# A change to a kernel

A Trainium2 kernel in raw Bass. Each change is traced through the code before it is run; then its result is given, and at the end why.

## The inputs

From the reference program:

~~~python
D_MODEL = 1024
BATCH = 1
SEQ = 512
DEPTH = 2
CHUNK = 64
N_MEM = 256
ROPE_THETA = 10000.0
LN_EPS = 1e-5
POOL_GROUPS = 4
POOL_GROUP_DIM = 128
POOL_WINDOWS = (2, 4, 8, 16)
POOL_WIDTH = POOL_GROUPS * POOL_GROUP_DIM
ATT_HEADS = 8
ATT_HEAD_DIM = 64
ATT_WIDTH = ATT_HEADS * ATT_HEAD_DIM
IDX_HEADS = 8
IDX_HEAD_DIM = 64
TOPK_MAX = 256
Q_BLOCK = 128
MEM_HEADS = 4
MEM_HEAD_DIM = 128
MEM_WIDTH = MEM_HEADS * MEM_HEAD_DIM
N_BRANCH = 3
BRANCH_WIDTH = 512
IN_WIDTHS = (POOL_WIDTH, ATT_WIDTH, ATT_WIDTH, ATT_WIDTH, IDX_HEADS * IDX_HEAD_DIM,
             IDX_HEAD_DIM, IDX_HEADS, MEM_WIDTH, N_BRANCH * D_MODEL)
D_IN = sum(IN_WIDTHS)
N_EXPERTS = 16
N_GROUPS = 4
EXPERTS_PER_GROUP = N_EXPERTS // N_GROUPS
TOP_K_EXPERTS = 2
GROUP_SCORE_TOPK = 2
D_EXPERT = 512
MOE_BLOCK = 128
DN_ALPHA = (2 * DEPTH) ** 0.25
DN_BETA = (8 * DEPTH) ** -0.25
DEPTH_2 = 1
D_MIX = D_MODEL
GDN_HEADS = 4
GDN_HEAD_DIM = 128
GDN_WIDTH = GDN_HEADS * GDN_HEAD_DIM
CONV_WIDTH = 5
def setup_inputs(seed=0):
    out = dict(first_inputs(seed))
    for name, value in second_inputs(seed + 1).items():
        if name != "x":
            out[name + "_2"] = value
    return out
def setup_inputs(seed=0):
    import zlib
    import numpy as np
    out = dict(_drawn_inputs(seed))
    spreads = {}
    factors = {'b_in': 2.771,
     'pool_scale': 7.681,
     'ffn1_norm_2': 6.005,
     'mix_norm_2': 4.627,
     'gdn_norm_w_2': 7.745,
     'q_norm_w_2': 8.0,
     'k_norm_w_2': 8.0,
     'rel_bias_2': 3.894,
     'ffn2_norm_2': 7.851}
    for name, (base, spread) in spreads.items():
        noise = np.random.default_rng([zlib.crc32(name.encode()), seed]).standard_normal(out[name].shape)
        drawn = base * np.exp(spread * noise) if base else spread * noise
        out[name] = jnp.asarray(drawn.astype(out[name].dtype))
    for name, factor in factors.items():
        out[name] = (out[name] * factor).astype(out[name].dtype)
    return out
~~~

## The kernel

This version passes the check below. Parts that the changes do not touch are left out, as marked.

~~~python
import concourse.bass as bass
import concourse.mybir as mybir
from contextlib import ExitStack
F32 = mybir.dt.float32
I32 = mybir.dt.int32
U32 = mybir.dt.uint32
ACT = mybir.ActivationFunctionType
ALU = mybir.AluOpType
AX = mybir.AxisListType
P = 128
S = 512
D = 1024
KC = D // P
NT = S // P
DEPTH = 2
# ... lines 16 to 19 left out
N_EXP, GROUPS, PER_GROUP = 16, 4, 4
D_EXP = 512
MOE_BLOCK = 128
N_BLK = (2 * S + N_EXP * (MOE_BLOCK - 1)) // MOE_BLOCK
IN_OF = OUT_OF = N_BLK // 2
LAST = (N_BLK - 1) * MOE_BLOCK
assert N_BLK % 2 == 1
DN_ALPHA = (2 * DEPTH) ** 0.25
# ... lines 28 to 32 left out
GH = 4
# ... lines 34 to 68 left out
def two_blocks(nc, a, out):
    ctx = ExitStack()
    with ctx:
        def sb(name, cols, dt=F32, rows=P):
            return ctx.enter_context(nc.sbuf_tensor(name, [rows, cols], dt))
        def sem(name):
            return ctx.enter_context(nc.semaphore(name))
        cst = sb("cst", 6 * P)
        identity, ones, block_ones, rot, reverse, tri = (cst[:, c * P:(c + 1) * P] for c in range(6))
        cos_t, sin_t = sb("cos_t", S), sb("sin_t", S)
        ring = [sb(f"ring{s}", PAIR) for s in range(SLOTS)]
        xT = sb("xT", KC * S)
        xtok = sb("xtok", NT * D)
# ... lines 82 to 85 left out
        bias_p, bias_g = sb("bias_p", DEPTH * N_G), sb("bias_g", DEPTH * 24)
        pool_scale, pool_rec = sb("pool_scale", DEPTH * 4), sb("pool_rec", 4 * 16)
        w_router, r_bias = sb("w_router", KC * N_EXP), sb("r_bias", N_EXP)
        inv_freq, blk_iota = sb("inv_freq", 1), sb("blk_iota", N_BLK)
        before = sb("before", PER_GROUP * PER_GROUP)
# ... lines 91 to 94 left out
        ln_T = sb("ln_T", 2 * DEPTH * 2 * KC)
# ... lines 96 to 108 left out
        pb = [ctx.enter_context(nc.psum_tensor(f"pb{i}", [P, S], F32)) for i in range(8)]
        xs_dram = nc.dram_tensor("xs_dram", (N_BLK * MOE_BLOCK, D), F32).ap()
        ys_dram = nc.dram_tensor("ys_dram", (N_BLK * MOE_BLOCK, D), F32).ap()
        rel_dram = nc.dram_tensor("rel_dram", (HEADS, 1024), F32)
        def grp(t, g, n=1, w=S):
            if isinstance(g, int):
                return t[:, g * w:(g + n) * w]
            return t[:, bass.ds(g * w, n * w)]
        def cut(ap, n):
            return ap.rearrange("p (g n) -> p g n", n=n)
# ... lines 119 to 128 left out
        score, work = take(S), take(S)
# ... lines 130 to 140 left out
        yg = [[grp(big, 15, 2), grp(big, 17, 2)], [grp(big, 24, 2), grp(big, 26, 2)], xs, [sr[:, at_idx:at_idx + D], sr[:, at_idx + D:at_idx + 2 * D]]]
        sel = score
        last_sel, last_selT = lg[0], lg[2]
        rt = take(1024)
        rat = [0]
        def rtile(cols):
            rat[0] += cols
            return rt[:, rat[0] - cols:rat[0]]
        r_score, r_biased, r_rank, r_pick, r_t = (rtile(NT * N_EXP) for _ in range(5))
# ... lines 150 to 155 stand in the diff
        sq_sum = am[:, 0:S]
        primed = stat[:, 63:64]
        at[0] = HEADS * 896 + NT * S + 2 * S
        sgl = [take(S) for _ in range(3)]
        sq2 = [take(S) for _ in range(2)]
        rs = take(S)
        at[0] = 0
# ... lines 163 to 182 left out
        cat = xtok[:, :]
# ... lines 184 to 195 left out
        pool_in, pool_mixed, pool_done = sem("pool_in"), sem("pool_mixed"), sem("pool_done")
        adm_loaded, masks_ready, sparse_done = sem("adm_loaded"), sem("masks_ready"), sem("sparse_done")
        staged, idx_ready, idx_copied, idx_used = sem("staged"), sem("idx_ready"), sem("idx_copied"), sem("idx_used")
        lg_ready, lg_masked, exp_done, p_ready = sem("logits_ready"), sem("logits_masked"), sem("exp_done"), sem("p_ready")
        tr_ready, pT_ready, pv_ready, att_done = sem("p_transposed"), sem("pT_ready"), sem("pv_ready"), sem("att_done")
        merged_ready = sem("merged_ready")
        gate_ready, gate_free, br_ready, br_free = sem("gate_ready"), sem("gate_free"), sem("br_ready"), sem("br_free")
        mix_ready = sem("mix_ready")
        ln_loaded, var_ready, std_ready, shift_ready = sem("ln_loaded"), sem("var_ready"), sem("std_ready"), sem("shift_ready")
        normed, tok_done = sem("rows_normed"), sem("rows_scaled")
        xtr_ready, xT_ready = sem("xtr_ready"), sem("xT_ready")
        sc_ready, sig_ready, pick_ready, rank_ready, dest_ready, route_ready = (
            sem(n) for n in ("router_logits", "router_scores", "picks_ready", "ranks_ready", "dest_ready", "route_ready"))
        sel_ready = sem("first_block_picked")
        last_picked, last_turned, last_copied = sem("last_block_picked"), sem("last_block_turned"), sem("last_block_copied")
        last_summed, last_added = sem("last_block_summed"), sem("last_block_added")
        xs_scattered = sem("xs_scattered")
        xs_loaded = [sem(f"xs_loaded{s}") for s in range(2)]
        xs_tr, xsT_ready = sem("xs_transposed"), sem("xsT_ready")
        up_ready, sil_ready, hid_ready = sem("up_ready"), sem("sil_ready"), sem("hid_ready")
        ht_ready, hT_ready, y_ready, y_copied = sem("h_transposed"), sem("hT_ready"), sem("y_ready"), sem("y_copied")
# ... lines 217 to 239 left out
        ROPE_CONSTS = [(work.bitcast(I32), a["positions"].partition_broadcast(P)), (inv_freq[:, :], a["inv_freq"])]
        CONSTS = [
# ... lines 242 to 244 left out
            (blk_iota[:, :], a["blk_iota"]), (before[:, :], a["before"]), (ln_T[:, :], a["ln_T"]), (normw[:, :], a["normw"]),
# ... lines 246 to 251 left out
        def alone(eng):
            eng.sem_inc(passed, 1)
        block = ctx.enter_context(nc.Block())
        @block.sync
        def _(sp):
            sp.dma_start(memT, a["memT"]).then_inc(mem_loaded, 16)
            with sp.Fori(0, DEPTH) as l:
                with sp.Fori(0, LAYER_STREAM // SLOTS) as i:
                    for s in range(SLOTS):
                        sp.wait_ge(slot_free, l * LAYER_PAIRS + i * SLOTS + s + 1)
                        sp.dma_start(ring[s][:, :], a["w_layer"][bass.ds(l * LAYER_STREAM + i * SLOTS + s, 1)]
# ... lines 263 to 265 left out
                def expert_pairs(b, first, count, at, slot):
                    e = sp.value_load(blk_e[0:1, bass.ds(b, 1)], min_val=0, max_val=N_EXP - 1)
                    for j in range(count):
                        u = (slot + j) % SLOTS
                        sp.wait_ge(slot_free, l * LAYER_PAIRS + LAYER_STREAM + at + j + 1)
                        sp.dma_start(ring[u][:, :], a["w_moe"][bass.ds((l * N_EXP + e) * MOE_PAIRS + first + j, 1)]
# ... lines 272 to 280 left out
            with sp.Fori(0, TAIL_PAIRS // SLOTS) as i:
                for s in range(SLOTS):
                    sp.wait_ge(slot_free, DEPTH * LAYER_PAIRS + i * SLOTS + s + 1)
                    sp.dma_start(ring[s][:, :], a["w_tail"][bass.ds(i * SLOTS + s, 1)]
# ... lines 285 to 291 left out
        def _(pool):
            zero = lnw[:, 0:D]
            nc.gpsimd.memset(zero, 0.0).then_inc(zero_ready, 1)
            pool.wait_ge(x_loaded, 16)
            pool.dma_start(xtok[:, :], a["xtok"]).then_inc(xtok_loaded, 16)
            pool.wait_ge(zero_ready, 1)
            with pool.Fori(0, N_BLK) as b:
                pool.dma_start(xs_dram[bass.ds(b * MOE_BLOCK, MOE_BLOCK), :], zero).then_inc(xs_zeroed, 16)
            pool.dma_start(ys_dram[LAST:LAST + MOE_BLOCK, :], zero).then_inc(xs_zeroed, 16)
            for s in range(2):
                pool.dma_start(ys_dram[s * MOE_BLOCK:(s + 1) * MOE_BLOCK, :], zero).then_inc(y_stored[s], 16)
            def scale_rows(m):
                pool.wait_ge(ln_loaded, 16 * (m + 1))
                alone(pool)
                for t in range(NT):
                    pool.wait_ge(xtr_ready, m * NT + t + 1)
# ... lines 308 to 316 stand in the diff
                pool.dma_start(adm, a["adm"]).then_inc(adm_loaded, 16)
                pool.wait_ge(pool_done, l + 1)
                pool.dma_start(cut(pw_b, P), a["pool_w"][bass.ds(l * 4, 4)].rearrange("g c e -> c g e")).then_inc(pool_w_loaded, 16)
                pool.wait_ge(att_done, l * NT + NT)
                pool.dma_start(ln_par, a["ln_par"][bass.ds(2 * l, 1), :].rearrange("a n -> (a n)").partition_broadcast(P)).then_inc(ln_loaded, 16)
                scale_rows(2 * l)
                pool.wait_ge(xs_zeroed, 16 * (N_BLK + 1))
# ... lines 324 to 326 left out
                for k in range(2):
                    for t in range(NT):
                        pool.indirect_dma_start(
                            out=xs_dram, out_offset=bass.IndirectOffsetOnAxis(
                                ap=dest[:, k * NT + t:k * NT + t + 1].bitcast(U32), axis=0),
                            in_=grp(xtok, t, 1, D), in_offset=None).then_inc(xs_scattered, 16)
                pool.wait_ge(xs_scattered, l * 128 + 128)
                pool.dma_start(ln_par, a["ln_par"][bass.ds(2 * l + 1, 1), :].rearrange("a n -> (a n)").partition_broadcast(P)).then_inc(ln_loaded, 16)
                for s in (1, 0):
                    pool.dma_start(xs[s], xs_dram[(2 - s) * MOE_BLOCK:(3 - s) * MOE_BLOCK, :]).then_inc(xs_loaded[s], 16)
                def load_behind(b, s):
                    pool.wait_ge(xs_tr, l * N_BLK + b + 1)
                    alone(pool)
                    pool.dma_start(xs[s], xs_dram[bass.ds((b + 2) * MOE_BLOCK, MOE_BLOCK), :]).then_inc(xs_loaded[s], 16)
                def store_y(b, s):
                    pool.wait_ge(y_copied, 2 * (l * N_BLK + b + 1) + 1)
                    alone(pool)
                    pool.dma_start(ys_dram[bass.ds(b * MOE_BLOCK, MOE_BLOCK), :], ysb[s]).then_inc(y_stored[s], 16)
# ... lines 345 to 356 left out
                for t in range(NT):
                    for k in range(2):
                        pool.indirect_dma_start(
                            out=yg[t][k], out_offset=None, in_=ys_dram,
                            in_offset=bass.IndirectOffsetOnAxis(
# ... lines 362 to 364 left out
            pool.wait_ge(xT_ready, 4 * KC + 1)
# ... lines 366 to 370 left out
            pool.dma_start(cut(hank, 896), bass.AP(tensor=rel_dram, offset=0, ap=[[1, P], [1024, HEADS], [1, 896]])).then_inc(hank_loaded, 16)
# ... lines 372 to 374 left out
        def _(pe):
            mm = nc.tensor.matmul
            def pair(j, l=None, i=0, per=1):
                base = DEPTH * LAYER_USES if l is None else l * LAYER_USES
# ... lines 379 to 392 left out
            def transpose_tile(m, t):
                pe.wait_ge(normed, m * NT + t + 1)
                if t >= 2:
                    pe.wait_ge(xT_ready, m * KC + 2 * (t - 1) + 1)
                alone(pe)
                for k in range(KC):
                    last = nc.tensor.transpose(pb[2 * (t % 2) + k // 4][:, k % 4 * P:(k % 4 + 1) * P], xtok[:, t * D + k * P:t * D + (k + 1) * P], identity)
                last.then_inc(xtr_ready, 1)
            def heads(n0, count, logits, values, tr, buf_p, buf_pT):
                for step in range(count + 3):
# ... lines 403 to 411 left out
                        if h >= 2:
                            pe.wait_ge(pT_ready, n0 + h - 1)
                        for t in range(tr(h)):
                            last = nc.tensor.transpose(pb[2 + h % 2][:, t * P:(t + 1) * P], buf_p[h % 3][:, t * P:(t + 1) * P], identity)
                        last.then_inc(tr_ready, 1)
                    if step >= 3:
                        h = step - 3
                        pe.wait_ge(pT_ready, n0 + h + 1)
                        values(h, buf_pT[h % 2]).then_inc(pv_ready, 1)
            pe.sem_inc(slot_free, SLOTS - 1)
            for ahead in (xT_ready, y_copied, hid_ready, ht_ready, g_o, pool_done):
                pe.sem_inc(ahead, 1)
            pe.sem_inc(lin_free, 2)
            pe.sem_inc(gate_free, 2)
            pe.sem_inc(br_free, 2)
            pe.sem_inc(ff_free, 3)
            pe.sem_inc(dn_free, 2)
            pe.wait_ge(mem_loaded, 16)
            with pe.Fori(0, DEPTH) as l:
                pe.wait_ge(xT_ready, l * 2 * KC + 1)
                for j in range(4):
                    w = pair(j, l)
                    for u in range(2):
                        linear(w, u, memT, l * LIN_LAYER + 2 * j + u, u, N_MEM)
                pe.wait_ge(loaded, N_CONST)
                L0 = l * LIN_LAYER + MEM_GROUPS
                def rotate(n):
                    if n >= 4:
                        pe.wait_ge(rot_used, l * N_ROT + n - 3)
                        alone(pe)
                    mm(pb[2 + n % 4][:], rot, grp(big, ROT_GROUPS[n]), start=True, stop=True).then_inc(rot_ready, 1)
                pe.wait_ge(x_loaded, 16)
                for p in range(N_G):
                    linear(pair(4 + p // 2, l), p % 2, xT, L0 + p, p % 2)
                    if 2 <= p < 2 + ROT_IDX:
                        pe.wait_ge(lin_free, L0 + p - 2 + 1 + 2)
                        alone(pe)
                        rotate(p - 2)
                    if p == AT_MV:
                        for t in range(2):
                            for c in range(4):
                                last = nc.tensor.transpose(pb[6 + t][:, c * P:(c + 1) * P], mvf[:, c * N_MEM + t * P:c * N_MEM + (t + 1) * P], identity)
# ... lines 454 to 521 left out
                with pe.Fori(0, 3) as n:
                    for q in range(2):
                        for d in range(4):
# ... lines 525 to 529 left out
                            for k in range(KC):
                                last = mm(pb[2 + d % 2][:], unit(w, u6 % 2, k), grp(xT, k), start=(k == 0), stop=(k == KC - 1))
# ... lines 532 to 544 left out
                def route_tile(t):
                    pe.wait_ge(xT_ready, 2 * l * KC + 2 * (t + 1) + 1)
                    alone(pe)
                    for k in range(KC):
                        last = mm(pb[4][:, t * N_EXP:(t + 1) * N_EXP], xT[:, k * S + t * P:k * S + (t + 1) * P],
                                  w_router[:, k * N_EXP:(k + 1) * N_EXP], start=(k == 0), stop=(k == KC - 1))
                    return last
                pe.wait_ge(merged_ready, (l + 1) * 24)
                for n in range(2):
                    for j in range(2):
                        w = pair(35 + 2 * n + j, l)
                        for x in range(4 * NT):
                            t, k = (x // 4, x % 4) if j else (x % NT, x // NT)
                            last = mm(pb[4 * n + t][:], merged[:, (4 * j + k) * S + t * P:(4 * j + k) * S + (t + 1) * P],
                                      w[:, k * S:(k + 1) * S], start=(j == 0 and k == 0), stop=(j == 1 and k == 3))
                            if x == 0:
                                last.then_inc(slot_free, 1)
                            if j == 1 and k == 3:
                                last.then_inc(mix_ready, 1)
                                if n == 1 and t >= 1:
# ... lines 565 to 581 stand in the diff
                        last = nc.tensor.transpose(pb[4 + k // 4][:, k % 4 * P:(k % 4 + 1) * P], xs[s][:, k * P:(k + 1) * P], identity)
                    last.then_inc(xs_tr, 1)
                def up(b, s, j0, i=0, per=1):
                    pe.wait_ge(xsT_ready, l * N_BLK + b + 1)
                    for m in range(2):
                        for j in range(2):
                            w = pair(j0 + 2 * m + j, l, i, per)
# ... lines 589 to 612 left out
                for c in range(KC):
                    for t in range(NT):
                        last = mm(pb[4 + c // 4][:, c % 4 * P:(c % 4 + 1) * P], xtok[:, t * D + c * P:t * D + (c + 1) * P],
                                  sel[:, t * P:(t + 1) * P], start=(t == 0), stop=(t == NT - 1))
# ... lines 617 to 655 left out
            def rms(m):
                pe.wait_ge(sq_summed, m + 1)
                mm(pb[7][:], ones, sq_sum, start=True, stop=True).then_inc(ss_ready, 1)
            def feed_forward(n, j0):
# ... lines 660 to 680 left out
                with pe.Fori(0, 4) as i:
                    for g in range(2):
# ... lines 683 to 685 left out
                            u = 3 * g + c // KC
                            opens = c % KC == 0 and u % 2 == 0
                            if c == 0 or opens:
                                w = pair(j0 + FC + u // 2, None, i)
                            last = mm(pb[6 + g][:], unit(w, u % 2, c % KC), grp(big, c), start=(c == 0), stop=(c == FC - 1))
                            if opens:
                                last.then_inc(slot_free, 1)
                        last.then_inc(dn_ready, 1)
                pe.wait_ge(dn_free, (n + 1) * KC + 2)
            pe.wait_ge(xT_ready, 4 * KC + 1)
            rms(0)
            feed_forward(0, 0)
            rms(1)
            pe.wait_ge(rel_copied, 2)
            for g in range(N_H):
                linear(pair(34 + g // 2), g % 2, xns[1], DEPTH * LIN_LAYER + g, g % 2, norm=1 if g == 0 else None)
                c = g - 4
                if 0 <= c < N_NORM:
                    pe.wait_ge(nsq_ready, c + 1)
                    if c >= 4:
                        pe.wait_ge(nsum_used, c - 3)
                    mm(pb[2 + c % 4][:], ones if c < 8 else block_ones, nsq[c % 2], start=True, stop=True).then_inc(nsum_ready, 1)
            pe.wait_ge(lin_free, DEPTH * LIN_LAYER + N_H + 2)
# ... lines 709 to 719 left out
            for r in range(2):
                h2 = slice(r * CH, (r + 1) * CH)
                last = mm(cut(pb[1][h2, 0:NCH * GH], GH), gtri[h2, :], cut(ga[h2, :], UN)[:, :, r * GH:(r + 1) * GH], start=True, stop=True)
# ... lines 723 to 727 left out
            A0 = DEPTH * NT * ATT
            with pe.Fori(0, NT) as b:
                pe.wait_ge(staged, b + 1)
                def logits2(h, bank):
# ... lines 732 to 734 left out
                    return mm(bank[:], reverse, hank[:, bass.ds(h * 896 + (NT - 1) * P - b * P, S)], start=False, stop=True)
# ... lines 736 to 742 left out
            pe.wait_ge(att_done, DEPTH * NT + NT)
# ... lines 744 to 834 left out
            for h in range(GH):
                pe.wait_ge(o_sq, h + 1)
                mm(pb[2 + h][:], ones, sq2[h % 2], start=True, stop=True).then_inc(o_ss, 1)
# ... lines 838 to 853 left out
            pe.wait_ge(lin_free, DEPTH * LIN_LAYER + N_H + KC + 2)
# ... lines 855 to 858 left out
        def _(act):
# ... lines 860 to 878 left out
            def norm_rows(m):
                fn(primed, ones[:, 0:1], ACT.Sqrt)
                for t in range(NT + 1):
                    if t < NT:
                        x = grp(xtok, t, 1, D)
                        act.wait_ge(var_ready, m * NT + t + 1)
                        alone(act)
                        fn(ln_mv[:, 12 + t:13 + t], ln_mv[:, 8 + t:9 + t], ACT.Sqrt).then_inc(std_ready, 1)
                        act.wait_ge(shift_ready, m * NT + t + 1)
                        alone(act)
                        fn(x, x, ACT.Identity, scale=ln_mv[:, 8 + t:9 + t], bias=ln_mv[:, 16 + t:17 + t]).then_inc(normed, 1)
# ... lines 890 to 896 stand in the diff
                                last.then_inc(xT_ready, 1)
            for dst, src in ROPE_CONSTS:
                act.dma_start(dst, src).then_inc(rope_loaded, 16)
            for dst, src in CONSTS:
                act.dma_start(dst, src).then_inc(loaded, 16)
            act.wait_ge(w_loaded[0], 16)
            act.dma_start(xT[:, :], a["xT"]).then_inc(x_loaded, 16)
            act.wait_ge(rope_arg, 1)
            fn(sin_t[:, :], relu2[0], ACT.Sin)
            fn(cos_t[:, :], relu2[1], ACT.Sin).then_inc(rope_sin, 1)
            act.wait_ge(loaded, N_CONST)
            with act.Fori(0, DEPTH) as l:
# ... lines 909 to 915 left out
                for p in range(N_G):
                    act.wait_ge(lin_ready, L0 + p + 1)
                    fn(grp(big, ORDER[p]), pb[p % 2][:], ACT.Identity, bias=bias_p[:, bass.ds(l * N_G + ORDER[p], 1)]).then_inc(lin_free, 1)
# ... lines 919 to 942 left out
                for g in range(4):
                    act.wait_ge(pool_mixed, l * 4 + g + 1)
                    last = fn(grp(big, G_POOL + g), pb[4 + g][:], ACT.Copy, scale=pool_scale[:, bass.ds(l * 4 + g, 1)])
                last.then_inc(pool_done, 1)
                act.drain()
                def result(x):
                    b, h = divmod(x, ATT)
                    if h in (HEADS - 1, ATT - 1):
# ... lines 951 to 953 left out
                        fn(cut(grp(big, g, 4), S)[:, :, b * P:(b + 1) * P], cut(pb[bank][:], P), ACT.Copy).then_inc(done, 1)
                heads(l * NT * ATT, NT * ATT, lambda x: keys(x // ATT) if x % ATT < HEADS else N_MEM,
                      lg, pT, result)
                with act.Fori(0, 12) as i:
                    for u in range(2):
# ... lines 959 to 961 left out
                        fn(relu2[u], pb[2 + u][:], ACT.Sigmoid, bias=bias_g[:, bass.ds(c, 1)]).then_inc(gate_free, 1)
                norm_rows(2 * l)
                fn(primed, ones[:, 0:1], ACT.Sigmoid)
                act.wait_ge(sc_ready, l + 1)
                fn(r_score, pb[4][:, 0:NT * N_EXP], ACT.Sigmoid).then_inc(sig_ready, 1)
# ... lines 967 to 1004 left out
            def rms(m, source=None, n0=0):
                fn(primed, ones[:, 0:1], ACT.Sqrt)
                act.drain()
                for k in range(KC):
# ... lines 1009 to 1012 left out
                    fn(sq2[k % 2] if k else sq_sum, grp(xT, k), ACT.Square).then_inc(sq_ready, 1)
                act.wait_ge(rvar, m + 1)
                fn(rs, rs, ACT.Sqrt).then_inc(rstd, 1)
            def feed_forward(n):
                def half(f, s):
                    act.wait_ge(ff_ready, n * FC + f + 1)
                    fn(sgl[s], pb[s][:], ACT.Silu).then_inc(ff_silu, 1)
                with act.Fori(0, FC // 3) as i:
                    for s in range(3):
                        half(i * 3 + s, s)
                half(FC - 1, 0)
            act.wait_ge(xT_ready, 4 * KC + 1)
            rms(0)
            feed_forward(0)
            act.wait_ge(rel_ready, 1)
            for c in range(2):
                fn(rel_row[:, c * S:(c + 1) * S], pb[c][0:HEADS, :], ACT.Copy).then_inc(rel_copied, 1)
            rms(1, dn_free, 2)
            for g in range(N_H):
                act.wait_ge(lin_ready, DEPTH * LIN_LAYER + g + 1)
                fn(grp(big, g), pb[g % 2][:], ACT.Copy).then_inc(lin_free, 1)
                if g - 2 in CONV_GROUPS:
# ... lines 1035 to 1060 left out
            A0 = DEPTH * NT * ATT
            with act.Fori(0, NT) as b:
                fn(lnw_b, lnw[:, bass.ds(b * S, S)], ACT.Copy)
                fn(cut(q2_b, P), cut(grp(big, H_SQ, 4), S)[:, :, bass.ds(b * P, P)], ACT.Copy).then_inc(staged, 1)
# ... lines 1065 to 1067 left out
                fn(cut(cat[:, 4 * S:8 * S], S)[:, :, bass.ds(b * P, P)], cut(pb[4][:], P), ACT.Copy).then_inc(att_done, 1)
            def back(n):
                return (NCH - 1) * CH - n * CH
            def place(n, r):
                at = n * CH if r == 0 else back(n)
                return slice(at, at + CH) if isinstance(at, int) else bass.ds(at, CH)
            def stage(n):
                for dst, g in ((ks, H_K), (qs, H_Q), (vs, H_V)):
                    for r in range(2):
                        last = fn(cut(dst, CH)[:, r * GH:(r + 1) * GH, :], cut(grp(big, g, 4), S)[:, :, place(n, r)], ACT.Copy)
                last.then_inc(g_staged, 1)
            def exps(n, par):
# ... lines 1080 to 1082 left out
                fn(gl[:, 0:GH].unsqueeze(2), cut(pb[4][:], CH)[:, 0:GH, CH - 1:CH], ACT.Copy)
                fn(gl[:, GH:UN].unsqueeze(2), cut(pb[4][:], CH)[:, GH:UN, 0:1], ACT.Copy)
# ... lines 1085 to 1091 left out
            def chunk(n, par, more):
# ... lines 1093 to 1111 left out
                fn(cut(of, S)[:, :, place(n, 0)], cut(pb[6][:, 0:LW], CH), ACT.Copy)
                fn(cut(ob, S)[:, :, place(n, 1)], cut(pb[7][:, 0:LW], CH), ACT.Copy).then_inc(g_o, 1)
# ... lines 1114 to 1129 left out
            rms(2, lin_free, DEPTH * LIN_LAYER + N_H + 2)
# ... lines 1131 to 1133 left out
        def _(dve):
# ... lines 1135 to 1151 left out
            def row_stats(t, c):
                v.bn_stats(ln_st[:, t * 12 + c * 6:t * 12 + (c + 1) * 6], xtok[:, t * D + c * S:t * D + (c + 1) * S])
            def row_norm(m, t):
                dve.drain()
                v.bn_aggr(ln_mv[:, 2 * t:2 * t + 2], ln_st[:, t * 12:(t + 1) * 12])
                dve.drain()
                r = ln_mv[:, 8 + t:9 + t]
                v.tensor_scalar(r, ln_mv[:, 2 * t + 1:2 * t + 2], LN_EPS, None, ALU.add).then_inc(var_ready, 1)
                dve.wait_ge(std_ready, m * NT + t + 1)
                alone(dve)
# ... lines 1162 to 1167 stand in the diff
            v.tensor_copy(ang, work.bitcast(I32))
            dve.drain()
            v.tensor_scalar(ang, ang, inv_freq[:, 0:1], None, ALU.mult)
            dve.drain()
            for c in range(2):
                v.tensor_scalar(turns, ang, 1.0 / TWO_PI, 0.25 * c, ALU.mult, ALU.add)
                dve.drain()
# ... lines 1175 to 1189 left out
            with dve.Fori(0, DEPTH) as l:
# ... lines 1191 to 1204 left out
                for b in range(1, NT):
                    w = keys(b)
                    admb, sc, wk = adm[:, b * S:b * S + w], score[:, 0:w], work[:, 0:w]
# ... lines 1208 to 1229 left out
                for g in range(4):
# ... lines 1231 to 1240 left out
                    v.tensor_tensor(work[:, 0:16], src[:, 0:16], x[:, 0:16], ALU.subtract)
                    v.scalar_tensor_tensor(out=x[:, 16:S], in0=src[:, 16:S], scalar=1.0 / w, in1=x[:, 16:S], op0=ALU.mult, op1=ALU.subtract)
                    dve.drain()
                    v.tensor_copy(x[:, 0:16], work[:, 0:16]).then_inc(pool_in, 1)
# ... lines 1245 to 1270 left out
                for n in range(2):
                    for t in range(NT):
                        dve.wait_ge(mix_ready, l * 2 * NT + n * NT + t + 1)
                        alone(dve)
                        x = xtok[:, t * D + n * S:t * D + (n + 1) * S]
                        v.scalar_tensor_tensor(out=x, in0=x, scalar=DN_ALPHA, in1=pb[4 * n + t][:], op0=ALU.mult, op1=ALU.add)
                        dve.drain()
# ... lines 1278 to 1283 stand in the diff
                dve.drain()
                def ranks(rank, val, sets, c):
                    n4 = [P, sets, PER_GROUP, PER_GROUP]
                    cmp = lambda t: t[:, 0:sets * 16].rearrange("p (s x y) -> p s x y", x=PER_GROUP, y=PER_GROUP)
                    one, other = val.unsqueeze(3).to_broadcast(n4), val.unsqueeze(2).to_broadcast(n4)
                    v.tensor_tensor(cmp(c[0]), other, one, ALU.is_gt)
                    v.tensor_tensor(cmp(c[1]), other, one, ALU.is_equal)
                    dve.drain()
                    v.tensor_tensor(cut(c[1][:, 0:sets * 16], 16), cut(c[1][:, 0:sets * 16], 16), before[:, :].unsqueeze(1).to_broadcast([P, sets, 16]), ALU.mult)
# ... lines 1293 to 1295 left out
                    v.tensor_reduce(rank, c[0][:, 0:sets * 16].rearrange("p (s x) -> p s x", x=PER_GROUP), AX.X, ALU.add)
                    dve.drain()
                ranks(r_rank, r4(r_biased), NT * GROUPS, r_cmp)
                v.tensor_scalar(r_pick, r_rank, 2.0, None, ALU.is_lt)
                dve.drain()
                v.tensor_tensor(r_t, r_pick, r_biased, ALU.mult)
                dve.drain()
                v.tensor_reduce(r_gsum, r4(r_t), AX.X, ALU.add)
                dve.drain()
                ranks(r_grank, cut(r_gsum, GROUPS), NT, r_cmp)
                v.tensor_scalar(r_gsum, r_grank, 0.0, None, ALU.is_equal)
                dve.drain()
                best = r_gsum.unsqueeze(2).to_broadcast([P, NT * GROUPS, PER_GROUP])
                v.tensor_tensor(r4(r_pick), r4(r_pick), best, ALU.mult).then_inc(pick_ready, 1)
                for k in range(2):
                    v.tensor_scalar(r_one[k], r_rank, float(k), None, ALU.is_equal)
                dve.drain()
# ... lines 1313 to 1334 stand in the diff
                dve.drain()
                for k in range(2):
                    v.tensor_reduce(r_dest[:, k * NT:(k + 1) * NT], cut(r_u[k], N_EXP), AX.X, ALU.add)
                dve.drain()
                v.tensor_copy(dest[:, :], r_dest).then_inc(dest_ready, 1)
                ends = cut(r_cmp[1][:, 0:N_BLK * N_EXP], N_EXP)
                v.tensor_tensor(ends, blk_iota[:, :].unsqueeze(2).to_broadcast([P, N_BLK, N_EXP]), r_end.unsqueeze(1).to_broadcast([P, N_BLK, N_EXP]), ALU.is_ge)
                dve.drain()
                v.tensor_reduce(r_blk, ends, AX.X, ALU.add)
                dve.drain()
                v.tensor_scalar(r_blk, r_blk, float(N_EXP - 1), None, ALU.min)
                dve.drain()
# ... lines 1347 to 1353 stand in the diff
                v.tensor_tensor(r_t, r_pick, r_score, ALU.mult)
                for k in range(2):
                    v.tensor_tensor(r_u[k], r_one[k], r_score, ALU.mult)
                dve.drain()
                v.tensor_reduce(r_sum, cut(r_t, N_EXP), AX.X, ALU.add)
                for k in range(2):
                    v.tensor_reduce(gate2[:, k * NT:(k + 1) * NT], cut(r_u[k], N_EXP), AX.X, ALU.add)
                dve.drain()
                v.reciprocal(r_sum, r_sum)
                dve.drain()
                for k in range(2):
                    v.tensor_tensor(gate2[:, k * NT:(k + 1) * NT], gate2[:, k * NT:(k + 1) * NT], r_sum, ALU.mult)
                v.tensor_scalar(r_last, r_dest, float(LAST), None, ALU.subtract)
                dve.drain()
# ... lines 1368 to 1374 stand in the diff
                dve.drain()
                v.tensor_tensor(last_sel, last_sel, lg[1], ALU.add).then_inc(last_picked, 1)
                v.tensor_scalar(r_last, r_last, 0.0, None, ALU.is_lt)
                dve.drain()
                v.tensor_tensor(gate2[:, :], gate2[:, :], r_last, ALU.mult)
                dve.drain()
                dve.wait_ge(xs_tr, l * N_BLK + 1)
# ... lines 1382 to 1384 left out
                for t in range(NT):
                    x = grp(xtok, t, 1, D)
# ... lines 1387 to 1392 left out
                def copy_y(b, s, use):
                    dve.wait_ge(y_ready, l * N_BLK + b + 1)
                    dve.wait_ge(y_stored[s], 16 * (l * OUT_OF + use) + 16)
                    v.tensor_copy(ysb[s][:, S:D], pb[3][:]).then_inc(y_copied, 1)
# ... lines 1397 to 1401 left out
                def add_gathered(t):
                    dve.wait_ge(y_back[t], 32 * l + 32)
                    x = grp(xtok, t, 1, D)
# ... lines 1405 to 1416 left out
                for t in range(NT):
                    dve.wait_ge(last_summed, l * NT + t + 1)
                    alone(dve)
                    for c in range(2):
                        x = xtok[:, t * D + c * S:t * D + (c + 1) * S]
                        last = v.tensor_tensor(x, x, pb[4 + 2 * (t % 2) + c][:], ALU.add)
                    last.then_inc(last_added, 1)
                    dve.drain()
# ... lines 1425 to 1430 stand in the diff
                    dve.drain()
                    v.tensor_tensor(sq_sum, sq_sum, sq2[k % 2], ALU.add).then_inc(sq_summed if k == KC - 1 else sq_used, 1)
            def rms(m):
                dve.wait_ge(ss_ready, m + 1)
                v.tensor_scalar(rs, pb[7][:], 1.0 / D, EPS, ALU.mult, ALU.add).then_inc(rvar, 1)
                dve.wait_ge(rstd, m + 1)
                v.reciprocal(rs, rs)
                dve.drain()
                for k in range(KC):
                    v.scalar_tensor_tensor(out=grp(xns[m], k), in0=grp(xT, k), scalar=normw[:, m * KC + k:m * KC + k + 1], in1=rs, op0=ALU.mult, op1=ALU.mult).then_inc(xn_ready, 1)
            def feed_forward(n):
# ... lines 1442 to 1448 left out
                for d in range(KC):
                    dve.wait_ge(dn_ready, n * KC + d + 1)
                    x = grp(xT, d)
# ... lines 1452 to 1455 left out
            dve.wait_ge(xT_ready, 4 * KC + 1)
# ... lines 1457 to 1459 left out
            dve.wait_ge(tok_done, 2 * DEPTH + 1)
# ... lines 1461 to 1463 left out
            def convolve(g):
                c = CONV_GROUPS.index(g)
                x, y = grp(big, g), ctmp[c % 2]
                dve.wait_ge(lin_free, DEPTH * LIN_LAYER + g + 1 + 2)
# ... lines 1468 to 1507 left out
            av = cut(ab[:, :], 16)
            v.tensor_copy(cut(gbeta[0:CH, :], GH), av[0:CH, :, UN:UN + GH])
            for n in range(NCH):
                v.tensor_copy(gbeta[CH:P, n * GH:(n + 1) * GH], av[CH:P, NCH - 1 - n, UN + GH:2 * UN])
            v.tensor_tensor(av[:, :, 0:UN], av[:, :, 0:UN], dtb[:, :].unsqueeze(1).to_broadcast([P, NCH, UN]), ALU.add)
# ... lines 1513 to 1515 left out
            v.tensor_tensor(cut(ga[:, :], UN), av[:, :, 0:UN], av[:, :, UN:16], ALU.max).then_inc(ab_ready, 1)
            dve.wait_ge(sp_ready, 1)
            v.scalar_tensor_tensor(out=cut(ga[:, :], UN), in0=av[:, :, 0:UN], scalar=0.0, in1=cut(ga[:, :], UN), op0=ALU.max, op1=ALU.add)
            v.tensor_scalar(alog[:, :], alog[:, :], -1.0, None, ALU.mult)
            dve.drain()
            v.tensor_tensor(cut(ga[:, :], UN), cut(ga[:, :], UN), alog[:, :].unsqueeze(1).to_broadcast([P, NCH, UN]), ALU.mult).then_inc(g_ready, 1)
            dve.wait_ge(gc_ready, 1)
            for r in range(2):
                v.tensor_copy(cut(half_ones[:, r * P:(r + 1) * P], CH), block_ones[:, r * CH:(r + 1) * CH].unsqueeze(1).to_broadcast([P, 2, CH]))
# ... lines 1525 to 1529 left out
            A0 = DEPTH * NT * ATT
# ... lines 1531 to 1537 left out
            dve.wait_ge(att_done, DEPTH * NT + NT)
# ... lines 1539 to 1542 left out
            def ident(heads):
                return id_pair[:, :].unsqueeze(1).to_broadcast([P, heads, CH])
            def over(t, n, w=GH):
                return t.unsqueeze(2).to_broadcast([P, w, n])
            def diagonals(n):
                v.tensor_copy(gs[:, :], gg[:, bass.ds(n * GH, GH)])
                v.tensor_copy(bs[:, :], gbeta[:, bass.ds(n * GH, GH)])
                dve.drain()
                v.tensor_tensor(cut(dg, CH), ident(GH), over(gs[:, :], CH), ALU.mult)
                v.tensor_tensor(cut(db, CH), ident(GH), over(bs[:, :], CH), ALU.mult).then_inc(g_diag, 1)
            def prepare_chunk(n, par, first):
# ... lines 1554 to 1556 left out
                own = cut(pb[5][:, 0:LW], CH)
                v.tensor_copy(gend[0:CH, :].unsqueeze(2), own[0:CH, :, CH - 1:CH])
                v.tensor_copy(gend[CH:P, :].unsqueeze(2), own[CH:P, :, 0:1])
                v.tensor_tensor(cut(dT, CH), own, over(gs[:, :], CH), ALU.subtract)
# ... lines 1561 to 1564 left out
                v.tensor_tensor(cut(vB, P), cut(pb[3][:], P), over(bs[:, :], P), ALU.mult)
# ... lines 1566 to 1571 left out
                v.tensor_tensor(cut(kdec[par], P), cut(pb[2][:], P), over(dfac[:, :], P), ALU.mult).then_inc(g_kv_used, 1)
# ... lines 1573 to 1583 left out
                v.tensor_tensor(cut(Mm, CH), ident(GH), cut(lbT, CH), ALU.subtract).then_inc(g_mats, 1)
            def half(t, g, c0=0):
                return t[:, c0 + g * LW // 2:c0 + (g + 1) * LW // 2]
            def first_level(n):
                for g in range(2):
                    dve.wait_ge(g_up, n * LEVELS * 2 + g + 1)
                    alone(dve)
                    v.tensor_tensor(cut(half(Tm, g), CH), ident(GH // 2), cut(half(pb[4 + g], g), CH), ALU.subtract)
                    v.tensor_tensor(half(lbT, g), half(lT, g), half(msk, g, LW), ALU.mult).then_inc(g_tm, 1)
            def chunk(n, par, left):
                with dve.Fori(0, LEVELS - 2) as q:
                    dve.drain()
                    for g in range(2):
# ... lines 1597 to 1599 left out
                        v.tensor_tensor(half(lbT, g), half(lT, g), msk[:, bass.ds((q + 2) * LW + g * (LW // 2), LW // 2)], ALU.mult)
# ... lines 1601 to 1612 left out
                v.tensor_tensor(cut(st[1 - par], P), cut(st[par], P), over(egl[par][:, :], P, UN), ALU.mult)
# ... lines 1614 to 1644 left out
            for d in range(KC):
                dve.wait_ge(lin_ready, DEPTH * LIN_LAYER + N_H + d + 1)
                x = grp(xT, d)
# ... lines 1648 to 1662 left out
def _constants():
# ... lines 1664 to 1670 left out
    cst = np.stack([np.eye(P), np.ones((P, P)), i[:, None] // 64 == i // 64, rot, np.eye(P)[::-1], i[:, None] < i], 1)
# ... lines 1672 to 1692 left out
def _layout(a):
# ... lines 1694 to 1711 left out
    out["xT"], out["xtok"] = by_feature(x), x.reshape(NT, P, D).transpose(1, 0, 2).reshape(P, NT * D)
    out["memT"], out["positions"] = by_feature(a["mem"][0]), a["positions"][0]
    layers, bp, bg = [], [], []
    for l in range(DEPTH):
# ... lines 1716 to 1730 left out
    out["w_moe"] = np.stack([
        m for l in range(DEPTH) for e in range(N_EXP)
# ... lines 1733 to 1746 left out
    out["pool_w"] = a["pool_w"].reshape(DEPTH * 4, P, P)
    out["pool_scale"] = a["pool_scale"].reshape(DEPTH * 4, P).T
    out["w_router"], out["router_bias"] = unit(a["w_router"]), a["router_bias"]
    out["ln_par"] = np.stack([cat([a[f"ln{n}_g"][l], a[f"ln{n}_b"][l]]) for l in range(DEPTH) for n in (1, 2)])
    out["ln_T"] = cat([a[f"ln{n}_{x}"][l].reshape(KC, P).T for l in range(DEPTH) for n in (1, 2) for x in "gb"], 1)
# ... lines 1752 to 1758 left out
def kernel(**inputs):
# ... lines 1760 to 1770 left out
    return got.reshape(P, KC, S).transpose(2, 1, 0).reshape(1, S, D)
~~~

## The check

Each version is built for the chip and then run in the instruction-level simulator with its race detector on. The run must end, and the outputs must be finite and agree with the reference within bounds. A version can fail by a data race, a semaphore race, a deadlock, NaN or inf, wrong values, a read of memory that it has not written, or a refusal by the build. The simulator fills memory that was never written with NaN and refuses most reads of bytes that still belong to an earlier tile.

## Change 1, to the kernel above

~~~diff
--- before.py
+++ after.py
@@ -150,6 +150,7 @@
         r_one, r_u = [rtile(NT * N_EXP) for _ in range(2)], [rtile(NT * N_EXP) for _ in range(2)]
         r_gsum, r_grank, r_nblk, r_end = (rtile(N_EXP) for _ in range(4))
         r_cmp = tmp
+        r_pre = rtile(NT * N_EXP)
         r_sum, r_dest, r_last, r_blk = rtile(NT), rtile(2 * NT), rtile(2 * NT), rtile(N_BLK)
         assert rat[0] <= 1024 and max(NT * GROUPS * PER_GROUP ** 2, N_BLK * N_EXP) <= S
         xns = [sr[:, 0:KC * S], xtok[:, :], xtok[:, :], xtok[:, :]]
@@ -308,9 +309,7 @@
                     alone(pool)
                     x = grp(xtok, t, 1, D)
                     nc.gpsimd.tensor_tensor(x, x, ln_par[:, 0:D], ALU.mult)
-                pool.drain()
-                for t in range(NT):
-                    x = grp(xtok, t, 1, D)
+                    pool.drain()
                     last = nc.gpsimd.tensor_tensor(x, x, ln_par[:, D:2 * D], ALU.add)
                 last.then_inc(tok_done, 1)
             with pool.Fori(0, DEPTH) as l:
@@ -565,17 +564,13 @@
                                     transpose_tile(2 * l, t - 1)
                                 if n == 1 and t >= 2:
                                     route_tile(t - 2)
+                transpose_tile(2 * l, NT - 1)
                 route_tile(NT - 2)
-                transpose_tile(2 * l, NT - 1)
+                mm(pb[7][:, 0:P], ones, tri, start=True, stop=True)
                 route_tile(NT - 1).then_inc(sc_ready, 1)
                 pe.wait_ge(pick_ready, l + 1)
-                for t in range(NT):
-                    for u in range(t + 1):
-                        last = mm(pb[1][:, t * N_EXP:(t + 1) * N_EXP], tri if u == t else ones,
-                                  r_pick[:, u * N_EXP:(u + 1) * N_EXP], start=(u == 0), stop=(u == t))
-                for t in range(NT):
-                    mm(pb[2][:, 0:N_EXP], ones, r_pick[:, t * N_EXP:(t + 1) * N_EXP], start=(t == 0), stop=(t == NT - 1))
-                mm(pb[2][:, P:2 * P], ones, tri, start=True, stop=True).then_inc(rank_ready, 1)
+                mm(pb[2][:, 0:NT * N_EXP], ones, r_pick, start=True, stop=True)
+                mm(pb[1][:, 0:NT * N_EXP], tri, r_pick, start=True, stop=True).then_inc(rank_ready, 1)
                 def transpose_xs(s, use):
                     pe.wait_ge(xs_loaded[s], 16 * (l * IN_OF + use + 1))
                     for k in range(KC):
@@ -890,7 +885,7 @@
                     if t >= 1:
                         act.wait_ge(xtr_ready, m * NT + t)
                         alone(act)
-                        for k in range(KC):
+                        for k in range(KC if t < NT else KC // 2):
                             last = fn(xT[:, k * S + (t - 1) * P:k * S + t * P], pb[2 * ((t - 1) % 2) + k // 4][:, k % 4 * P:(k % 4 + 1) * P],
                                       ACT.Identity, scale=ln_T[:, bass.ds(m * 2 * KC + k, 1)], bias=ln_T[:, bass.ds(m * 2 * KC + KC + k, 1)])
                             if k % 4 == 3:
@@ -1162,6 +1157,14 @@
                 v.reciprocal(r, ln_mv[:, 12 + t:13 + t])
                 dve.drain()
                 v.tensor_scalar(ln_mv[:, 16 + t:17 + t], ln_mv[:, 2 * t:2 * t + 1], r, -1.0, ALU.mult, ALU.mult).then_inc(shift_ready, 1)
+            def last_half(m):
+                t = NT - 1
+                dve.wait_ge(xtr_ready, m * NT + NT)
+                alone(dve)
+                for k in range(KC // 2, KC):
+                    last = v.tensor_scalar(xT[:, k * S + t * P:k * S + (t + 1) * P], pb[2 * (t % 2) + k // 4][:, k % 4 * P:(k % 4 + 1) * P],
+                                           ln_T[:, bass.ds(m * 2 * KC + k, 1)], ln_T[:, bass.ds(m * 2 * KC + KC + k, 1)], ALU.mult, ALU.add)
+                last.then_inc(xT_ready, 1)
             dve.sem_inc(tok_done, 1)
             dve.wait_ge(rope_loaded, 16 * len(ROPE_CONSTS))
             ang, turns = score, lg[0]
@@ -1278,6 +1281,7 @@
                         row_stats(t, n)
                         if n == 1:
                             row_norm(2 * l, t)
+                last_half(2 * l)
                 dve.wait_ge(sig_ready, l + 1)
                 r4 = lambda t: t.rearrange("p (t g e) -> p (t g) e", t=NT, e=PER_GROUP)
                 v.tensor_tensor(cut(r_biased, N_EXP), cut(r_score, N_EXP), r_bias[:, :].unsqueeze(1).to_broadcast([P, NT, N_EXP]), ALU.add)
@@ -1313,22 +1317,30 @@
                 for k in range(2):
                     v.tensor_tensor(r4(r_one[k]), r4(r_one[k]), best, ALU.mult)
                 dve.wait_ge(rank_ready, l + 1)
-                v.tensor_scalar(r_end, pb[2][:, 0:N_EXP], 1.0 / MOE_BLOCK, None, ALU.mult)
+                tile_sums = cut(pb[2][:, 0:NT * N_EXP], N_EXP)
+                v.tensor_reduce(r_end, tile_sums.rearrange("p t e -> p e t"), AX.X, ALU.add)
+                v.memset(r_pre[:, 0:N_EXP], 0.0)
+                v.tensor_copy(r_pre[:, N_EXP:2 * N_EXP], pb[2][:, 0:N_EXP])
+                dve.drain()
+                v.tensor_scalar(r_end, r_end, 1.0 / MOE_BLOCK, None, ALU.mult)
+                v.tensor_tensor(r_pre[:, 2 * N_EXP:3 * N_EXP], r_pre[:, N_EXP:2 * N_EXP], pb[2][:, N_EXP:2 * N_EXP], ALU.add)
                 dve.drain()
                 full = S // MOE_BLOCK
                 some = cut(r_cmp[0][:, 0:N_EXP * full], full)
                 v.tensor_tensor(some, r_end.unsqueeze(2).to_broadcast([P, N_EXP, full]), blk_iota[:, 0:full].unsqueeze(1).to_broadcast([P, N_EXP, full]), ALU.is_gt)
                 v.memset(r_grank, 1.0)
+                v.tensor_tensor(r_pre[:, 3 * N_EXP:], r_pre[:, 2 * N_EXP:3 * N_EXP], pb[2][:, 2 * N_EXP:3 * N_EXP], ALU.add)
                 dve.drain()
                 v.tensor_reduce(r_nblk, some, AX.X, ALU.add)
                 dve.drain()
+                v.tensor_tensor(r_pre, pb[1][:, 0:NT * N_EXP], r_pre, ALU.add)
                 v.tensor_tensor_scan(r_end, r_grank, r_nblk, 0.0, op0=ALU.mult, op1=ALU.add)
                 dve.drain()
                 v.tensor_tensor(r_nblk, r_end, r_nblk, ALU.subtract)
                 dve.drain()
                 v.tensor_scalar(r_nblk, r_nblk, float(MOE_BLOCK), None, ALU.mult)
                 dve.drain()
-                v.tensor_tensor(cut(r_t, N_EXP), cut(pb[1][:, 0:NT * N_EXP], N_EXP), r_nblk.unsqueeze(1).to_broadcast([P, NT, N_EXP]), ALU.add)
+                v.tensor_tensor(cut(r_t, N_EXP), cut(r_pre, N_EXP), r_nblk.unsqueeze(1).to_broadcast([P, NT, N_EXP]), ALU.add)
                 dve.drain()
                 for k in range(2):
                     v.tensor_tensor(r_u[k], r_one[k], r_t, ALU.mult)
@@ -1347,7 +1359,7 @@
                 v.tensor_copy(blk_e[:, :], r_blk).then_inc(route_ready, 1)
                 n3 = [P, NT, MOE_BLOCK]
                 for k in range(2):
-                    v.tensor_tensor(cut(work if k else sel, MOE_BLOCK), pb[2][:, P:P + MOE_BLOCK].unsqueeze(1).to_broadcast(n3),
+                    v.tensor_tensor(cut(work if k else sel, MOE_BLOCK), pb[7][:, 0:MOE_BLOCK].unsqueeze(1).to_broadcast(n3),
                                     r_dest[:, k * NT:(k + 1) * NT].unsqueeze(2).to_broadcast(n3), ALU.is_equal)
                 dve.drain()
                 v.tensor_tensor(sel, sel, work, ALU.add).then_inc(sel_ready, 1)
@@ -1368,7 +1380,7 @@
                 picked = [cut(last_sel, MOE_BLOCK), cut(lg[1], MOE_BLOCK)]
                 over = lambda t, k: t[:, k * NT:(k + 1) * NT].unsqueeze(2).to_broadcast(n3)
                 for k in range(2):
-                    v.tensor_tensor(picked[k], pb[2][:, P:P + MOE_BLOCK].unsqueeze(1).to_broadcast(n3), over(r_last, k), ALU.is_equal)
+                    v.tensor_tensor(picked[k], pb[7][:, 0:MOE_BLOCK].unsqueeze(1).to_broadcast(n3), over(r_last, k), ALU.is_equal)
                 dve.drain()
                 for k in range(2):
                     v.tensor_tensor(picked[k], picked[k], over(gate2, k), ALU.mult)
@@ -1425,6 +1437,7 @@
                     for c in range(2):
                         row_stats(t, c)
                     row_norm(2 * l + 1, t)
+                last_half(2 * l + 1)
             def add_square(m, k):
                 if k:
                     dve.wait_ge(sq_ready, m * KC + k + 1)
~~~

### Trace

1. The hunks in order.
 - `r_pre = rtile(NT * N_EXP)`: 64 more columns of `rt`.
 - `scale_rows`: the drain and the add move into the tile loop, on `xtok`.
 - PE: `transpose_tile(2 * l, NT - 1)` now precedes `route_tile(NT - 2)`. `ones @ tri` goes to bank 7. Tile totals go to `pb[2]` and in-tile ranks to `pb[1]`.
 - ACT `norm_rows`: tile 3 is copied only for k 0..3.
 - DVE gets `last_half`: tile 3, k 4..7, bank 3 to `xT`, one `xT_ready`. It is called for m = 2l and m = 2l+1.
 - DVE ranks: `r_pre` prefixes.
 - DVE `sel` and `picked` read `pb[7]` instead of `pb[2]`.

2. Space in `rt`. N_BLK = 3056 // 128 = 23. Columns: 5*64 + 4*64 + 4*16 + 64 + 4 + 8 + 8 + 23 = 747, below 1024. The `r_cmp` assertion is unchanged. Space holds.

3. `scale_rows`. For t = 0 the Pool waits `xtr_ready` m*4+1, multiplies, drains, then adds on the same x. For t = 3 the same holds, and `last` is the add of tile 3 with `tok_done`. Each add follows a drain after its own multiply. Both operations touch tile t only after PE has transposed it. The count of `tok_done` stays one per call.

4. Ranks. Can the new sums give the old numbers? Formerly `pb[1]` of tile t held tri times tile t plus ones times tiles u < t. Now `pb[1]` holds tri times each tile, and `pb[2]` the total of each. `r_pre` slices: 0 is zero, 1 is total 0, 2 is slice 1 plus total 1, 3 is slice 2 plus total 2. Slice 2 is written after the drain behind slice 1. Slice 3 follows the next drain. The add of `pb[1]` comes after two more drains. Every slice is written before it is read. `r_end` is the reduce over t of the four totals, scaled after a drain. Each DVE operation has one PSUM input. The output is 64 columns in one bank. Values match.

5. Banks 1 and 2 before the rank matmuls. PE waits `pick_ready`, which DVE gives after `sig_ready`. ACT gives that after all of `norm_rows`, so its reads of banks 1 and 2 are over. DVE's own read of bank 3 precedes the picks.

6. Bank 7. Is it free when `ones @ tri` is written? Its earlier reader is DVE's `pb[4 * n + t]` with n = 1, t = 3. That read precedes `row_norm` of tile 3, then `normed`, which `transpose_tile` of tile 3 has waited for. PE writes bank 7 after that. `rank_ready` comes on a later matmul, and matmuls complete in program order, so DVE's reads see it. The later user, if the up products use bank 7, waits `xsT_ready`; the printed DVE code reads `pb[7]` for `picked` before it waits `xs_tr`. The lines that name the up banks and signal `xsT_ready` are left out. No failure is shown there.

7. Tile 3 copies. Banks are 2*(3%2)+k//4: ACT reads bank 2 and DVE bank 3, so no shared bank. ACT's tile 2 copies are in banks 0 and 1. The `xT` slices are disjoint. `tensor_scalar` with two [P,1] fp32 scalars from SBUF is legal for DVE, which may read PSUM. It computes x*g + b, as the ACT form did.

8. Counts of `xT_ready` per m. Before: 4 tiles times 2 = 8. Now: ACT gives 6 for tiles 0..2 and 1 for tile 3, DVE gives 1. The total is 8, so thresholds m*KC+1 and the +9 of `route_tile(3)` keep their meaning.

9. Intermediate thresholds. The increments now come from two engines. Which waits lie between?
 - `transpose_tile` t = 2 and, for m = 2l, `route_tile(0)` wait m*KC+3; `transpose_tile` t = 3 and, for m = 2l, `route_tile(1)` wait m*KC+5. DVE's increment needs `xtr_ready` m*4+4, which comes after these, so it cannot count toward them.
 - `route_tile(2)` waits 2l*KC + 7. With the initial 1, that is six increments, meant as both halves of tiles 0, 1 and 2.

10. Can DVE's increment fall among those six? For l = 0, m = 0, ACT's order at t = 3 is: Sqrt for tile 3, then the Identity with `normed`, reaching 4, then the copies of tile 2, eight of them, with increments at k = 3 and k = 7. PE's `transpose_tile(0, 3)` needs `normed` >= 4 and `xT_ready` >= 5. The value is 1 + 4 = 5 after tiles 0 and 1, so it can pass before any copy of tile 2. It then raises `xtr_ready` to 4. `last_half(0)` waits for exactly that value and nothing from ACT's tile 2 copies.

11. So a legal order is: ACT copies tile 2, k 0..3 (`xT_ready` 6); PE transposes tile 3; DVE finishes `last_half` (7); PE's wait in `route_tile(2)` for 7 passes. ACT's k 4..7 of tile 2 are then not yet written, while `route_tile(2)` reads `xT[:, k*S+256:k*S+384]` for all k. The new issue order puts the transposes of tile 3 ahead of this wait, which makes the DVE increment available to it. No later wait stands between.

12. Does anything order ACT's tile 2 copies before `last_half`? DVE's chain goes through `std_ready` and `normed` for tile 3, both issued before the tile 2 copies on ACT. `sig_ready` is waited only after `last_half`. Nothing closes the question. The same arrangement repeats at l = 1 with threshold 16 + 7 = 23. For m = 2l+1 no +7 wait is printed, so only the router is exposed.

13. Deadlock: tile 3's transposition needs nothing from `route_tile(2)`, and `last_half` needs only PE and earlier DVE work. No cycle appears.

14. Weighing. The wait for 7 can be met by different increment sets from ACT and DVE. This is structural in every layer. The read of tile 2's second half goes stale only if the DVE increment really comes early, but the wait that guards it is ambiguous whatever the timing, so the semaphore race ranks before the data race. The arithmetic and banks otherwise hold. The expected outcome is a semaphore race on `xT_ready` at `route_tile(NT - 2)`.

Verdict before the run: it fails with a semaphore race (chance of passing: 8 in 100).

### Result

The version failed with a semaphore race.

~~~text
SemaphoreRace: PE (I-2475) waits for semaphore $156 xT_ready >= 7, which can be met by Activation (I-5931) (incremented it to 6), Activation (I-5935) (incremented it to 7) and also by Activation (I-5931) (incremented it to 6), DVE (I-8258) (incremented it to 9): on hardware the wait may pass after either.
~~~

## Trying a fix

Steps 10 to 12 found this. PE's wait is `route_tile(2)` at l = 0: Activation's 6 and 7 are tile 2's halves, and DVE's "9" is `last_half(0)`. That increment must be ordered behind Activation's 7, which also keeps the earlier transposition of tile 3.

~~~diff
--- before.py
+++ after.py
@@ -1160,4 +1160,5 @@
             def last_half(m):
                 t = NT - 1
+                dve.wait_ge(xT_ready, m * KC + 2 * (NT - 1) + 1)
                 dve.wait_ge(xtr_ready, m * NT + NT)
                 alone(dve)
~~~

DVE now waits for m*KC + 7, which only ACT's six increments of this m can complete, so its own lands after them and cannot replace one. The total stays 8 per m, and both calls are covered. ACT's tile 2 copies need only shifts that DVE has already given and transposes that PE issues first, so no cycle forms. The remaining risk is a fault hidden so far, above all bank 7 against the left-out up products. Chance of passing: 82 in 100.

The patched version passed the check.

The patch cures the fault: tile 2's copies now precede DVE's increment, though the patched version was not run on a chip. Given up is overlap between DVE's half of tile 3 and ACT's tile 2 copies, also for m = 2l+1, where no +7 wait is printed. "must be ordered behind Activation's 7" is too strong: `route_tile(NT - 2)` before `transpose_tile(2 * l, NT - 1)` would order it after the wait.

## Why change 1 failed

An increment that a wait for at least a count did not count is safe if it is ordered after the wait, or after the increments that the wait counted. DVE's increment was ordered after neither. In the passing kernel ACT alone made all eight increments per norm, in queue order.

By the code, a run on a chip could go wrong: the router may read stale `xT` (not run). The Trainium skill's PSUM page says the ScalarE and VectorE queues are each FIFO, which orders nothing between the two.

The trace in hindsight. The forecast was right. Steps 10 to 12 decided it: they give the early order and find nothing that holds DVE's increment behind ACT's tile 2 copies. The simulated run took the other order, so the message reports what is allowed and shows no stale read. For layer 1 the start value 1, 16 increments of layer 0 and six more make 23, as step 12 has it. The 747 columns also hold. Step 6 left the up banks and the `xsT_ready` signal open because their lines are left out. The patched version keeps the bank 7 lines, so its pass shows that the check finds no race there.

To carry over. When part of a copy moves to a second engine that increments the same semaphore, list every intermediate threshold and ask whether the new increment is ordered after that wait, or after the increments that the wait is meant to count, especially where the issue order of waits was also changed.
